# A change to a kernel

A Trainium2 kernel in Tile for eight cores. Each change is traced through the code before it is run; then its result is given, and at the end why.

## The inputs

From the reference program:

~~~python
D_MODEL = 2048
BATCH = 1
SEQ = 256
DEPTH = 1
MLA_HEADS = 16
MLA_QK_DIM = 128
MLA_V_DIM = 128
MLA_Q_RANK = 512
MLA_KV_RANK = 256
IDX_HEADS = 16
IDX_DIM = 64
IDX_TOPK_MAX = 256
Q_BLOCK = 128
GLA_HEADS = 4
GLA_KEY_DIM = D_MODEL // 2
GLA_VAL_DIM = D_MODEL
GLA_GATE_RANK = 16
GLA_GATE_TAU = 16.0
GLA_CHUNK = 64
FFN_HIDDEN = -(-8 * D_MODEL // (3 * 256)) * 256
N_MIXERS = 2
DEEPNORM_ALPHA = (2 * DEPTH) ** 0.25
DEEPNORM_BETA = (8 * DEPTH) ** -0.25
NORM_EPS = 1e-5
kernel_name = "hybrid_dsa_gla_deepnorm"
_drawn_inputs = setup_float32
def setup_float32(seed: int = 0) -> dict:
    key = jax.random.key(0)
    ks = iter(jax.random.split(key, 64))
    def nrm(shape, scale):
        return jax.random.normal(next(ks), shape, jnp.float32) * scale
    def gain(n):
        return 1.0 + nrm((n,), 0.02)
    D, F = D_MODEL, FFN_HIDDEN
    beta = DEEPNORM_BETA
    inp = {"x": nrm((BATCH, SEQ, D), 1.0)}
    inp["l0_w_in"] = nrm((D, MLA_Q_RANK + MLA_KV_RANK + IDX_DIM + IDX_HEADS), D ** -0.5)
    inp["l0_q_norm"] = gain(MLA_Q_RANK)
    inp["l0_kv_norm"] = gain(MLA_KV_RANK)
    inp["l0_w_uq"] = nrm((MLA_Q_RANK, MLA_HEADS * MLA_QK_DIM), MLA_Q_RANK ** -0.5)
    inp["l0_w_qidx"] = nrm((MLA_Q_RANK, IDX_HEADS * IDX_DIM), MLA_Q_RANK ** -0.5)
    inp["l0_w_uk"] = nrm((MLA_HEADS, MLA_QK_DIM, MLA_KV_RANK), MLA_KV_RANK ** -0.5)
    inp["l0_w_uv"] = nrm((MLA_HEADS, MLA_KV_RANK, MLA_V_DIM), MLA_KV_RANK ** -0.5)
    inp["l0_w_out"] = nrm((MLA_HEADS * MLA_V_DIM, D), beta * (MLA_HEADS * MLA_V_DIM) ** -0.5)
    inp["l0_ln1_g"] = gain(D)
    inp["l0_ln1_b"] = nrm((D,), 0.02)
    inp["l0_ffn_gate"] = nrm((D, F), D ** -0.5)
    inp["l0_ffn_up"] = nrm((D, F), D ** -0.5)
    inp["l0_ffn_down"] = nrm((F, D), beta * F ** -0.5)
    inp["l0_ln2_g"] = gain(D)
    inp["l0_ln2_b"] = nrm((D,), 0.02)
    inp["l1_w_in"] = nrm((D, 2 * GLA_KEY_DIM + 2 * GLA_VAL_DIM + GLA_GATE_RANK), D ** -0.5)
    inp["l1_w_gk_up"] = nrm((GLA_GATE_RANK, GLA_KEY_DIM), GLA_GATE_RANK ** -0.5)
    inp["l1_b_gk"] = nrm((GLA_KEY_DIM,), 0.1)
    inp["l1_head_norm"] = gain(GLA_VAL_DIM // GLA_HEADS)
    inp["l1_w_out"] = nrm((GLA_VAL_DIM, D), beta * GLA_VAL_DIM ** -0.5)
    inp["l1_ln1_g"] = gain(D)
    inp["l1_ln1_b"] = nrm((D,), 0.02)
    inp["l1_ffn_gate"] = nrm((D, F), D ** -0.5)
    inp["l1_ffn_up"] = nrm((D, F), D ** -0.5)
    inp["l1_ffn_down"] = nrm((F, D), beta * F ** -0.5)
    inp["l1_ln2_g"] = gain(D)
    inp["l1_ln2_b"] = nrm((D,), 0.02)
    return inp
def setup_float32(seed=0):
    import zlib
    import numpy as np
    out = dict(_drawn_inputs(seed))
    spreads = {}
    factors = {'l0_q_norm': 5.219,
     'l0_kv_norm': 8.0,
     'l0_ln1_g': 2.674,
     'l0_ln1_b': 2.734,
     'l0_ln2_g': 2.791,
     'l0_ln2_b': 2.75}
    for name, (base, spread) in spreads.items():
        noise = np.random.default_rng([zlib.crc32(name.encode()), seed]).standard_normal(out[name].shape)
        drawn = base * np.exp(spread * noise) if base else spread * noise
        out[name] = __import__('jax').numpy.asarray(drawn.astype(out[name].dtype))
    for name, factor in factors.items():
        out[name] = (out[name] * factor).astype(out[name].dtype)
    return out
def setup_inputs():
    return {k: jnp.asarray(v).astype(jnp.bfloat16) for k, v in setup_float32(0).items()}
~~~

## The kernel

This version passes the check below.

~~~python
from contextlib import ExitStack
import concourse.bass as bass
import concourse.masks as masks
from concourse import mybir
BF = mybir.dt.bfloat16
F32 = mybir.dt.float32
I32 = mybir.dt.int32
ACT = mybir.ActivationFunctionType
ALU = mybir.AluOpType
AX = mybir.AxisListType
ENG = mybir.EngineType
ALL = ("core_a", "core_b", "hbm")
EPS = 1e-5
ALPHA = 2.0 ** 0.25
NEG = -1.0e30
P = 106
def input_shard_spec():
    return {
        "l0_w_in": (None, ALL),
        "l0_w_uq": (None, ALL),
        "l0_w_uk": (ALL, None, None),
        "l0_w_uv": (ALL, None, None),
        "l0_w_out": (None, ALL),
        "l0_ffn_gate": (None, ALL),
        "l0_ffn_up": (None, ALL),
        "l0_ffn_down": (ALL, None),
    }
def kernel(tc, ins, outs):
    nc = tc.nc
    V, S, T, GP = nc.vector, nc.scalar, nc.tensor, nc.gpsimd
    out = outs[0]
    pid_v = nc.vector.partition_id()
    pid_s = nc.sync.partition_id()
    with ExitStack() as es:
        pool = es.enter_context(tc.sbuf_pool(name="sb", bufs=1))
        pp = es.enter_context(tc.psum_pool(name="ps", bufs=4))
        es_a = ExitStack()
        pool_a = es_a.enter_context(tc.sbuf_pool(name="sba", bufs=1))
        def sb(shape, dt, name):
            return pool.tile(shape, dt, name=name)
        def sa(shape, dt, name):
            return pool_a.tile(shape, dt, name=name)
        def bank(name, dt=F32):
            return pp.tile([128, 512 if dt == F32 else 1024], dt, name=name, tag="bank")
        def hold(name):
            return pp.tile([128, 512], F32, name=name, tag="hold", bufs=4)
        ld = nc.sync.dma_start
        OWN = sb([P, 8, 64], BF, "OWN")
        G = sb([P, 8, 512], BF, "G")
        GS = sb([128, 8, 4], F32, "GS")
        MK = sb([128, 4, 128], BF, "MK")
        O = {g: sb([128, 8, 2, n], BF, f"O{g}") for g, n in (("E", 64), ("A", 64), ("B", 128))}
        RG = {g: sb([128, 8, 2, n], BF, f"RG{g}") for g, n in (("E", 66), ("A", 64), ("B", 128))}
        SR = [sb([128, 8, 2], F32, f"SR{a}") for a in range(2)]
        RES = [sb([128, 256], BF, f"RES{a}") for a in range(2)]
        Y = [sb([128, 8, 256], BF, f"Y{a}") for a in range(2)]
        OU = [sb([128, 8, 256], BF, f"OU{a}") for a in range(2)]
        shared = [OWN, G, GS, MK] + list(O.values()) + list(RG.values()) + SR + RES + Y + OU
        cc = es.enter_context(
            tc.collective(
                replica_groups=[list(range(8))],
                shared_outs=[t[:] if t is not RG["E"] else t[:, :, :, 0:64] for t in shared],
                sems=len(shared) + 3,
            )
        )
        sems = list(cc.sems)
        es.enter_context(tc.manual_schedule(engines={ENG.PE, ENG.Pool, ENG.DVE, ENG.Activation, ENG.SP}))
        def bcast(dst, src, **kw):
            sem = sems.pop(0)
            inc = cc.remote_dma_broadcast_einops(dst, src, remote_sem=sem, **kw)
            cc.wait_inc(sem, inc, acquire=[dst])
        x_sb = sa([128, 2, 2, 1024], BF, "x_sb")
        xr = ins["x"][0].rearrange("(a p) d -> p a d", p=128)
        xh = ins["x"][0].rearrange("(a p) (h d) -> p a h d", p=128, h=2)
        wi = sa([128, 2, 8, P], BF, "wi")
        wir = ins["l0_w_in"].rearrange("(h p j) c -> p h j c", p=128, h=2)
        ld(out=x_sb[:, 0, 0], in_=xh[:, 0, 0])
        ld(out=wi[:, 0], in_=wir[:, 0])
        ld(out=x_sb[:, 0, 1], in_=xh[:, 0, 1])
        ld(out=wi[:, 1], in_=wir[:, 1])
        ld(out=x_sb[:, 1, 0], in_=xh[:, 1, 0])
        ld(out=x_sb[:, 1, 1], in_=xh[:, 1, 1])
        idb = sb([128, 128], BF, "idb")
        masks.make_identity(nc, idb[:])
        idf = sb([128, 128], F32, "idf")
        masks.make_identity(nc, idf[:])
        pi = sa([64, 4], I32, "pi")
        GP.iota(pi[:, 0:1], pattern=[[0, 1]], base=0, channel_multiplier=1)
        ui = sa([64, 240], I32, "ui")
        GP.iota(ui[:], pattern=[[1, 240]], base=-112, channel_multiplier=0)
        cm = sa([64, 64], BF, "cm")
        masks.make_causal_mask(nc, cm[:], mask_val=NEG)
        epsv = sb([128, 1], F32, "epsv")
        V.memset(epsv[:], EPS)
        dum = sb([128, 1], F32, "dum")
        rows = sa([1, 3, 848], BF, "rows")
        nc.scalar.dma_start(out=rows[:, 0, 0:512], in_=ins["l0_q_norm"].rearrange("(o n) -> o n", o=1))
        nc.scalar.dma_start(out=rows[:, 0, 512:768], in_=ins["l0_kv_norm"].rearrange("(o n) -> o n", o=1))
        S.activation(dum[:], epsv[:], ACT.Sqrt)
        junk = sb([128, 512], BF, "junk")
        V.memset(junk[:], 0.25)
        ones_b = sb([128, 1], BF, "ones_b")
        V.memset(ones_b[:], 1.0)
        V.memset(rows[:, 0, 768:848], 1.0)
        V.memset(rows[:, 1:3], 0.0)
        V.memset(rows[:, 1, 0:512], 1.0 / 512)
        V.memset(rows[:, 2, 512:768], 1.0 / 256)
        wq = sa([P, 5, 1024], BF, "wq")
        GP.memset(wq[64:P, 4, :], 0.0)
        wukn = sa([128, 2, 424], BF, "wukn")
        GP.memset(wukn[:], 0.0)
        wuq = sa([P, 5, 256], BF, "wuq")
        GP.memset(wuq[64:P, 4, :], 0.0)
        wuv = sa([P, 4, 2, 128], BF, "wuv")
        GP.memset(wuv[:, 0], 0.0)
        GP.memset(wuv[:, 3], 0.0)
        ld(out=wq[:, 0:4], in_=ins["l0_w_qidx"][0:424].rearrange("(r p) c -> p r c", p=P))
        ld(out=wq[0:88, 4], in_=ins["l0_w_qidx"][424:512])
        ld(out=wukn[:, :, 88:344], in_=ins["l0_w_uk"].rearrange("h d r -> d h r"))
        def warm(n, w=512):
            wp = bank("warm")
            for _ in range(n):
                T.matmul(wp[:, 0:w], junk[:, 0:128], junk[:, 0:w], start=True, stop=True)
        ones_f = sb([128, 128], F32, "ones_f")
        GP.memset(ones_f[:], 1.0)
        bdh = sa([128, 8, 64], BF, "bdh")
        bdl = sa([128, 8, 64], BF, "bdl")
        GP.memset(bdh[:], 0.0)
        GP.memset(bdl[:], 0.0)
        tm = sa([64, 65], F32, "tm")
        GP.memset(tm[:, 64:65], -1.0e29)
        warm(5)
        xT = sa([128, 2, 8, 256], BF, "xT")
        xv = x_sb[:].rearrange("p a h (q j) -> p a h j q", j=8)
        pj = [hold("pj0"), hold("pj1")]
        gcol = sa([P, 1], F32, "gcol")
        flg = sa([P, 2], BF, "flg")
        pay_o = sa([P, 8, 2, 2, 16], BF, "pay_o")
        pay = sa([P, 2, 256], BF, "pay")
        sq = sa([P, 256], BF, "sq")
        def x_tr(a, h):
            for j0, j1, eng in ((0, 5, V.tensor_copy), (5, 8, S.copy)):
                tp = bank("tp", BF)
                for j in range(j0, j1):
                    T.transpose(tp[:, (j - j0) * 128 : (j - j0) * 128 + 128], xv[:, a, h, j], idb[:])
                eng(
                    xT[:, h, j0:j1, a * 128 : a * 128 + 128],
                    tp[:, 0 : (j1 - j0) * 128].rearrange("p (j t) -> p j t", t=128),
                )
        def x_mm(a, h):
            for j in range(8):
                T.matmul(pj[a][:P, 0:128], wi[:, h, j], xT[:, h, j, a * 128 : a * 128 + 128], start=h == 0 and j == 0, stop=h == 1 and j == 7)
        def pay_own(a):
            pv = pj[a][:P, 0:128].rearrange("p (s t) -> p s t", t=16)
            S.mul(pay_o[:, :, 0, a], pv, gcol[:])
            V.scalar_tensor_tensor(out=pay_o[:, :, 1, a], in0=pv, scalar=gcol[:], in1=pay_o[:, :, 0, a], op0=ALU.mult, op1=ALU.subtract)
        def pay_nat(a):
            for l, eng in ((0, S.copy), (1, V.tensor_copy)):
                eng(pay[:, l, a * 128 : a * 128 + 128].rearrange("p (s t) -> p s t", t=16), pay_o[:, :, l, a])
        swp = sa([64, 64], F32, "swp")
        hsel = sa([P, 4], BF, "hsel")
        gsel = sa([P, 4], BF, "gsel")
        with nc.allow_low_precision("0/1 masks"):
            V.tensor_reduce(out=hsel[:], in_=idf[:P, 90:106].rearrange("p (i a) -> p a i", a=4), axis=AX.X, op=ALU.add)
            V.tensor_reduce(out=gsel[:], in_=idf[:P, 90:106].rearrange("p (g i) -> p g i", g=4), axis=AX.X, op=ALU.add)
        s0 = sa([128, 32], F32, "s0")
        V.tensor_reduce(out=s0[:], in_=idf[:].rearrange("p (q c) -> p c q", q=4), axis=AX.X, op=ALU.add)
        ksel = sa([P, 2, 64], BF, "ksel")
        V.tensor_copy(ksel[:, 0], idf[:P, 26:90])
        V.tensor_copy(ksel[:, 1], idf[:P, 26:90])
        rown_ = sa([1, 3, P], BF, "rown_")
        V.tensor_copy(rown_[:], rows[:, :, bass.ds(pid_v * P, P)])
        x_tr(0, 0)
        warm(5, 128)
        V.tensor_scalar(out=pi[:, 1:2], in0=pi[:, 0:1], scalar1=15, scalar2=None, op0=ALU.bitwise_and)
        V.tensor_scalar(out=pi[:, 2:3], in0=pi[:, 0:1], scalar1=16, scalar2=None, op0=ALU.bitwise_and)
        V.tensor_scalar(out=pi[:, 3:4], in0=pi[:, 0:1], scalar1=32, scalar2=None, op0=ALU.bitwise_and)
        pf = sa([64, 4], F32, "pf")
        V.tensor_copy(pf[:], pi[:])
        V.tensor_scalar(out=pf[:, 0:1], in0=pf[:, 2:3], scalar1=-8.0, scalar2=None, op0=ALU.mult)
        V.scalar_tensor_tensor(out=pf[:, 0:1], in0=pf[:, 3:4], scalar=4.0, in1=pf[:, 0:1], op0=ALU.mult, op1=ALU.add)
        V.tensor_tensor(out=pf[:, 0:1], in0=pf[:, 0:1], in1=pf[:, 1:2], op=ALU.subtract)
        x_mm(0, 0)
        x_tr(0, 1)
        gps = bank("gps")
        for i in range(3):
            T.matmul(gps[:P, i : i + 1], rown_[0:1, i], ones_b[0:1, 0:1], start=True, stop=True)
        V.tensor_copy(gcol[:], gps[:P, 0:1])
        V.tensor_copy(flg[:], gps[:P, 1:3])
        warm(3, 128)
        wdm = sa([64, 240], F32, "wdm")
        V.tensor_copy(wdm[:], ui[:])
        V.tensor_scalar(out=wdm[:], in0=wdm[:], scalar1=pf[:, 0:1], scalar2=0.0, op0=ALU.add, op1=ALU.is_gt)
        bia = sa([64, 128], F32, "bia")
        V.tensor_scalar(out=bia[:], in0=wdm[:, bass.ds(pid_v * (-16) + 112, 128)], scalar1=NEG, scalar2=None, op0=ALU.mult)
        x_mm(0, 1)
        x_tr(1, 0)
        x_tr(1, 1)
        x_mm(1, 0)
        pay_own(0)
        x_mm(1, 1)
        pay_own(1)
        pay_nat(0)
        bcast(OWN[:], pay_o[:].rearrange("p s l a t -> p s (l a t)"), rearrange="R p S f -> S p R f")
        pay_nat(1)
        bcast(G[:], pay[:].rearrange("p l t -> p (l t)"), repeat="R p f -> S p R f")
        for a in range(2):
            S.activation(sq[:, a * 128 : a * 128 + 128], pj[a][:P, 0:128], ACT.Square)
        warm(4, 128)
        stp = bank("stp")
        for a in range(2):
            T.matmul(stp[:, 2 * a : 2 * a + 2], sq[:, a * 128 : a * 128 + 128], flg[:], start=True, stop=True)
        spay = sa([128, 4], F32, "spay")
        V.tensor_copy(spay[:], stp[:, 0:4])
        V.tensor_copy(swp[:, 0:32], idf[:64, 32:64])
        V.tensor_copy(swp[:, 32:64], idf[:64, 0:32])
        c8 = sa([8, 8, 16], BF, "c8")
        V.tensor_copy(c8[:], idf[0:8, 0:8].unsqueeze(2).broadcast_to([8, 8, 16]))
        eq16 = sa([128, 16], F32, "eq16")
        V.tensor_reduce(out=eq16[:], in_=idf[:].rearrange("p (c q) -> p q c", c=8), axis=AX.X, op=ALU.add)
        bones = sb([128, 8, 16], F32, "bones")
        V.tensor_scalar(out=bones[:], in0=eq16[:].unsqueeze(1).broadcast_to([128, 8, 16]), scalar1=1.0 / 2048, scalar2=None, op0=ALU.mult)
        idn = sb([128, 128], BF, "idn")
        V.tensor_scalar(out=idn[:], in0=idf[:], scalar1=-1.0, scalar2=None, op0=ALU.mult)
        bcast(GS[:], spay[:], repeat="R p f -> S p R f")
        xo = sa([128, 2, 256], BF, "xo")
        lnrow = sa([16, 2, 128], BF, "lnrow")
        lnown = sa([2, 2, 128], BF, "lnown")
        ln2r = sa([8, 2, 256], BF, "ln2r")
        wo = sb([128, 16, 256], BF, "wo")
        wor = ins["l0_w_out"].rearrange("(h p) c -> p h c", p=128)
        gu = sb([128, 16, 1408], BF, "gu")
        gr = ins["l0_ffn_gate"].rearrange("(j p) c -> p j c", p=128)
        ur = ins["l0_ffn_up"].rearrange("(j p) c -> p j c", p=128)
        wd = sb([128, 6, 2048], BF, "wd")
        dr = ins["l0_ffn_down"]
        def ld_g(c0, c1, k0, k1):
            d0 = c0 - 64 if c0 >= 64 else 640 + c0
            ld(out=gu[:, k0:k1, d0 : d0 + c1 - c0], in_=gr[:, k0:k1, c0:c1])
        def ld_u(c0, c1, k0, k1):
            ld(out=gu[:, k0:k1, 704 + c0 : 704 + c1], in_=ur[:, k0:k1, c0:c1])
        def hold_g(c, k):
            GP.memset(gu[0:1, k, c : c + 1], 0.0)
        GP.memset(wuq[0:1, 0, 0:1], 0.0)
        ld(out=wuq[:, 0:4], in_=ins["l0_w_uq"][0:424].rearrange("(r p) c -> p r c", p=P))
        ld(out=wuq[0:88, 4], in_=ins["l0_w_uq"][424:512])
        uv = ins["l0_w_uv"].rearrange("h r v -> r h v")
        ld(out=wuv[88:106, 0], in_=uv[0:18])
        ld(out=wuv[:, 1], in_=uv[18:124])
        ld(out=wuv[:, 2], in_=uv[124:230])
        ld(out=wuv[0:26, 3], in_=uv[230:256])
        for k in range(0, 12, 4):
            ld_g(64, 448, k, k + 4)
            ld_u(0, 448, k, k + 4)
            if k == 4:
                ld(out=lnrow[:, 0], in_=ins["l0_ln1_g"].rearrange("(j p) -> j p", p=128))
                ld(out=lnrow[:, 1], in_=ins["l0_ln1_b"].rearrange("(j p) -> j p", p=128))
                ld(out=lnown[:, 0], in_=ins["l0_ln1_g"][bass.ds(pid_s * 256, 256)].rearrange("(j p) -> j p", p=128))
                ld(out=lnown[:, 1], in_=ins["l0_ln1_b"][bass.ds(pid_s * 256, 256)].rearrange("(j p) -> j p", p=128))
                ld(out=ln2r[:, 0], in_=ins["l0_ln2_g"].rearrange("(c n) -> c n", c=8))
                ld(out=ln2r[:, 1], in_=ins["l0_ln2_b"].rearrange("(c n) -> c n", c=8))
                ld(out=xo[:], in_=xr[:, :, bass.ds(pid_s * 256, 256)])
        for i in range(2):
            ld(out=wo[:, 8 * i : 8 * i + 8], in_=wor[:, 8 * i : 8 * i + 8])
        wl = sa([P, 2, 4, 32], BF, "wl")
        for l in range(2):
            GP.tensor_tensor(
                out=wl[:, l],
                in0=OWN[:, 7, l * 32 : l * 32 + 32].unsqueeze(1).broadcast_to([P, 4, 32]),
                in1=hsel[:].unsqueeze(2).broadcast_to([P, 4, 32]),
                op=ALU.mult,
            )
        wuk = sa([P, 4, 2, 128], BF, "wuk")
        for hh in range(2):
            tp = bank("tpk", BF)
            for r in range(4):
                T.transpose(tp[:P, r * 128 : r * 128 + 128], wukn[:, hh, r * P : r * P + P], idb[:])
            S.copy(wuk[:, :, hh], tp[:P, 0:512].rearrange("p (r d) -> p r d", r=4))
        qi = [hold("qi0"), hold("qi1")]
        for b in range(2):
            for mm in range(4):
                m = 4 * b + mm
                for l in range(2):
                    for r in range(5):
                        T.matmul(qi[b][:, mm * 32 : mm * 32 + 32], wq[:, r, m * 128 : m * 128 + 128], OWN[:, r, l * 32 : l * 32 + 32], start=mm == 0 and l == 0 and r == 0, stop=l == 1 and r == 4, skip_group_check=True)
            if b == 0:
                wcp = hold("wcp")
                for l in range(2):
                    T.matmul(wcp[:, 0:4], wl[:, l].rearrange("p a t -> p (a t)"), gsel[:], start=l == 0, stop=l == 1)
            qv = qi[b][:, 0:128].rearrange("p (m t) -> p m t", m=4)
            ms = slice(4 * b, 4 * b + 4)
            V.tensor_copy(bdh[0:64, ms, 0:32], qv[0:64])
            V.tensor_copy(bdh[64:128, ms, 32:64], qv[64:128])
            for e in range(2):
                ps, cs = slice(64 * e, 64 * e + 64), slice(32 * e, 32 * e + 32)
                V.tensor_tensor(out=bdl[ps, ms, cs], in0=qv[ps], in1=bdh[ps, ms, cs], op=ALU.subtract)
        kxp = bank("kxp")
        T.matmul(kxp[:, 0:512], ksel[:].rearrange("p a d -> p (a d)"), G[:, 7], start=True, stop=True)
        kx = sa([128, 512], BF, "kx")
        S.copy(kx[:], kxp[:])
        wsel = sa([128, 4, 32], F32, "wsel")
        V.tensor_tensor(
            out=wsel[:],
            in0=s0[:].unsqueeze(1).broadcast_to([128, 4, 32]),
            in1=wcp[:, 0:4].unsqueeze(2).broadcast_to([128, 4, 32]),
            op=ALU.mult,
        )
        kps, qps = [], []
        def k_mm(hh, n0, n1):
            if n0 == 0:
                kps.append(hold("kp"))
            for n in range(n0, n1):
                T.matmul(kps[hh][:, 0:256], wuk[:, n // 2, hh], G[:, 4 + n // 2, n % 2 * 256 : n % 2 * 256 + 256], start=n == 0, stop=n == 7)
        ss = sa([128, 2, 2], F32, "ss")
        rsd = sa([128, 2, 2], F32, "rsd")
        scq = sa([128, 2], F32, "scq")
        dg = sa([128, 2, 128], F32, "dg")
        k_mm(0, 0, 4)
        rls = []
        def lg_mm(g):
            lg = bank("lg")
            for mm in range(2):
                m = 2 * g + mm
                o_ = lg[64 * mm : 64 * mm + 64, 0:256]
                T.matmul(o_, bdh[:, m], kx[:, 0:256], start=True, stop=False)
                T.matmul(o_, bdh[:, m], kx[:, 256:512], start=False, stop=False)
                T.matmul(o_, bdl[:, m], kx[:, 0:256], start=False, stop=True)
            rl = sa([128, 256], F32, f"rl{g}")
            rls.append(rl)
            if g % 2 == 0:
                S.activation(rl[:], lg[:, 0:256], ACT.Relu)
            else:
                V.tensor_scalar(out=rl[:], in0=lg[:, 0:256], scalar1=0.0, scalar2=None, op0=ALU.max)
        sc = hold("sc")
        def sc_mm(g):
            for h in range(2):
                T.matmul(sc[:, h * 32 : h * 32 + 32], rls[g][:, h * 128 : h * 128 + 128], wsel[:, g], start=g == 0 and h == 0, stop=g == 3, skip_group_check=True)
        V.tensor_reduce(out=ss[:].rearrange("p a c -> p (a c)"), in_=GS[:].rearrange("p r c -> p c r"), axis=AX.X, op=ALU.add)
        lg_mm(0)
        S.activation(rsd[:], ss[:], ACT.Sqrt, bias=epsv[:])
        lg_mm(1)
        sc_mm(0)
        lg_mm(2)
        sc_mm(1)
        lg_mm(3)
        V.reciprocal(rsd[:], rsd[:])
        sc_mm(2)
        for a in range(2):
            S.mul(dg[:, a], idf[:], rsd[:, a, 1:2])
        k_mm(0, 4, 8)
        kr = sa([128, 2, 256], F32, "kr")
        S.copy(kr[:, 0], kps[0][:, 0:256])
        sc_mm(3)
        scs = sa([128, 64], F32, "scs")
        V.tensor_copy(scs[:], sc[:, 0:64])
        wt = bank("wt")
        T.transpose(wt[0:64, 0:128], scs[:], idf[:])
        W = sa([64, 128], F32, "W")
        V.tensor_tensor(out=W[:], in0=wt[0:64, 0:128], in1=bia[:], op=ALU.add)
        Wk = sa([64, 128], F32, "Wk")
        mx = sa([64, 64], F32, "mx")
        for i in range(8):
            src = W if i == 0 else Wk
            V.max(mx[:, 8 * i : 8 * i + 8], src[:])
            if i < 7:
                V.match_replace(out=Wk[:], in_to_replace=mx[:, 8 * i : 8 * i + 8], in_values=src[:], imm_value=-3.0e30)
        V.tensor_scalar(out=scq[:], in0=rsd[:, :, 0], scalar1=128.0 ** -0.5, scalar2=None, op0=ALU.mult)
        qh = sa([128, 2, 256], BF, "qh")
        ql = sa([128, 2, 256], BF, "ql")
        kh = sa([128, 2, 256], BF, "kh")
        kl = sa([128, 2, 256], BF, "kl")
        rkp = bank("rkp")
        for a in range(2):
            T.matmul(rkp[:, a * 128 : a * 128 + 128], ones_f[:], dg[:, a], start=True, stop=True)
        rk = sa([128, 256], F32, "rk")
        S.copy(rk[:], rkp[:, 0:256])
        k_mm(1, 0, 8)
        S.copy(kr[:, 1], kps[1][:, 0:256])
        for hh in range(2):
            GP.tensor_tensor(out=kr[:, hh], in0=kr[:, hh], in1=rk[:], op=ALU.mult)
        S.activation(dum[:], rsd[:, 0, 0:1], ACT.Exp)
        for hh in range(2):
            qp = hold("qp")
            n = 0
            for r in range(5):
                for l in range(2):
                    T.matmul(qp[:, 0:256], wuq[:, r, hh * 128 : hh * 128 + 128], G[:, r, l * 256 : l * 256 + 256], start=n == 0, stop=n == 9)
                    n += 1
            S.copy(qh[:, hh], qp[:, 0:256])
            qps.append(qp)
            S.copy(kh[:, hh], kr[:, hh])
            GP.tensor_tensor(out=kl[:, hh], in0=kr[:, hh], in1=kh[:, hh], op=ALU.subtract)
        vv = sa([128, 2, 2, 128], BF, "vv")
        def v_mm(a):
            vp = bank("vp")
            for r in range(4):
                T.matmul(vp[:, 0:256], G[:, 4 + r, a * 128 : a * 128 + 128], wuv[:, r].rearrange("p h v -> p (h v)"), start=r == 0, stop=r == 3)
            S.mul(vv[:, a].rearrange("p h v -> p (h v)"), vp[:, 0:256], rsd[:, a, 1:2])
        sw = bank("sw")
        T.matmul(sw[0:64, 0:64], swp[:], mx[:], start=True, stop=True)
        v_mm(0)
        v_mm(1)
        V.tensor_tensor(out=tm[:, 0:63], in0=sw[0:64, 62::-1], in1=mx[:, 0:63], op=ALU.min)
        V.tensor_tensor(out=tm[:, 63:64], in0=sw[0:64, 63:64], in1=mx[:, 63:64], op=ALU.max)
        thr = sa([64, 1], F32, "thr")
        V.tensor_reduce(out=thr[:], in_=tm[:], axis=AX.X, op=ALU.max)
        mneg = sa([64, 128], BF, "mneg")
        V.tensor_scalar(out=mneg[:], in0=W[:], scalar1=thr[:], scalar2=NEG, op0=ALU.is_lt, op1=ALU.mult)
        bcast(MK[:], mneg[:], repeat="R (j p) s -> S (R p) j s", sizes={"j": 4})
        hold_g(0, 12)
        ld_g(64, 448, 12, 16)
        ld_u(0, 448, 12, 16)
        for a in range(2):
            T.matmul(qps[a][:, 0:256], idn[:], qh[:, a], start=False, stop=True, skip_group_check=True)
            S.copy(ql[:, a], qps[a][:, 0:256])
        GR = {"E": (0, 64, 0, 64), "A": (64, 64, 64, 128), "B": (128, 128, 0, 256)}
        sps = {}
        for g, (t0, nt, pb, n) in GR.items():
            sp = hold(f"sp{g}")
            sps[g] = sp[pb : pb + nt, 0 : 2 * n].rearrange("p (h s) -> p h s", h=2)
            for hh in range(2):
                T.matmul(sps[g][:, hh], qh[:, hh, t0 : t0 + nt], kh[:, hh, 0:n], start=hh == 0, stop=False, skip_group_check=True)
                T.matmul(sps[g][:, hh], qh[:, hh, t0 : t0 + nt], kl[:, hh, 0:n], start=False, stop=False, skip_group_check=True)
                T.matmul(sps[g][:, hh], ql[:, hh, t0 : t0 + nt], kh[:, hh, 0:n], start=False, stop=False, skip_group_check=True)
                if g == "E":
                    T.matmul(sps[g][:, hh], idb[0:64, 0:64], cm[:], start=False, stop=hh == 1, skip_group_check=True)
        tpl = bank("tpl", BF)
        for i in range(2):
            T.transpose(tpl[:, i * 16 : i * 16 + 16], lnrow[:, i], idb[0:16, 0:16])
            T.transpose(tpl[:, 32 + i * 2 : 34 + i * 2], lnown[:, i], idb[0:2, 0:2])
        tpx = bank("tpx", BF)
        for m in range(2):
            for a in range(2):
                T.transpose(tpx[:, m * 256 + a * 128 : m * 256 + a * 128 + 128], xo[:, a, m * 128 : m * 128 + 128], idb[:])
        gb = sb([128, 16, 2], BF, "gb")
        lno = sb([128, 2, 2], F32, "lno")
        lna = sb([128, 2, 2], F32, "lna")
        xg = sb([128, 2, 256], F32, "xg")
        xres = sb([128, 2, 256], F32, "xres")
        nab = sb([128, 2, 6, 2], F32, "nab")
        g2b2 = sb([128, 2, 256], BF, "g2b2")
        def vecs():
            S.copy(lno[:].rearrange("p i m -> p (i m)"), tpl[:, 32:36])
            S.mul(lna[:].rearrange("p i m -> p (i m)"), tpl[:, 32:36], ALPHA)
            S.copy(gb[:], tpl[:, 0:32].rearrange("p (i k) -> p k i", i=2))
            for m in range(2):
                S.mul(xg[:, m], tpx[:, m * 256 : m * 256 + 256], lna[:, 0, m : m + 1])
            S.mul(xres[:], tpx[:, 0:512].rearrange("p (m t) -> p m t", m=2), ALPHA)
            S.copy(RG["E"][:, :, :, 64:66], gb[:].rearrange("p (r m) c -> p r m c", m=2))
        mxa, nb, su, rs, pe, tpp, pT, op = {}, {}, {}, {}, {}, {}, {}, {}
        for g, (t0, nt, pb, n) in GR.items():
            ps = slice(pb, pb + nt)
            mxa[g] = sa([128, 2], F32, f"mxa{g}")[ps]
            nb[g] = sa([128, 2], F32, f"nb{g}")[ps]
            su[g] = sa([128, 2], F32, f"su{g}")[ps]
            rs[g] = sa([128, 2], F32, f"rs{g}")[ps]
            pe[g] = [sa([128, n], BF, f"pe{g}{hh}")[ps] for hh in range(2)]
            pT[g] = sa([128, 2, max(n // 128, 1), nt], BF, f"pT{g}")
        def sm_mask(g):
            t0, nt, pb, n = GR[g]
            a = t0 // 128
            mkv = MK[:].rearrange("p (h a) s -> p a h s", a=2)[:, a, 0 : a + 1]
            for hh in range(2):
                T.matmul(sps[g][:, hh].rearrange("p (h s) -> p h s", h=a + 1), idb[:, pb : pb + nt], mkv, start=False, stop=hh == 1, skip_group_check=True)
        def sm_max(g):
            V.tensor_reduce(out=mxa[g], in_=sps[g], axis=AX.X, op=ALU.max)
        def sm_nb(g):
            t0, nt, pb, n = GR[g]
            a = t0 // 128
            V.tensor_scalar(out=nb[g], in0=mxa[g], scalar1=scq[pb : pb + nt, a : a + 1], scalar2=-1.0, op0=ALU.mult, op1=ALU.mult)
        def sm_exp(g):
            t0, nt, pb, n = GR[g]
            a = t0 // 128
            for hh in range(2):
                S.activation(pe[g][hh], sps[g][:, hh], ACT.Exp, bias=nb[g][:, hh : hh + 1], scale=scq[pb : pb + nt, a : a + 1], accum_out=su[g][:, hh : hh + 1])
        def sm_div(g, hh):
            V.reciprocal(rs[g][:, hh : hh + 1], su[g][:, hh : hh + 1])
            V.tensor_scalar(out=pe[g][hh], in0=pe[g][hh], scalar1=rs[g][:, hh : hh + 1], scalar2=None, op0=ALU.mult)
        def sm_tr(g, hh):
            t0, nt, pb, n = GR[g]
            tpp[g, hh] = bank("tpp", BF)
            w = min(n, 128)
            for s_ in range(max(n // 128, 1)):
                T.transpose(tpp[g, hh][0:w, s_ * nt : s_ * nt + nt], pe[g][hh][:, s_ * 128 : s_ * 128 + w], idb[pb : pb + nt, pb : pb + nt])
        def sm_pt(g, hh, eng):
            t0, nt, pb, n = GR[g]
            w = min(n, 128)
            eng(pT[g][0:w, hh].rearrange("p s t -> p (s t)"), tpp[g, hh][0:w, 0 : max(n // 128, 1) * nt])
        def sm_pv(g, hh):
            t0, nt, pb, n = GR[g]
            w = min(n, 128)
            ns = max(n // 128, 1)
            if hh == 0:
                op[g] = bank("op")
            for s_ in range(ns):
                T.matmul(op[g][:, hh * nt : hh * nt + nt], vv[0:w, s_, hh], pT[g][0:w, hh, s_], start=s_ == 0, stop=s_ == ns - 1)
        def sm_out(g, eng):
            nt = GR[g][1]
            oa = sa([128, 2, nt], BF, f"oo{g}")
            eng(oa[:], op[g][:, 0 : 2 * nt].rearrange("p (h t) -> p h t", h=2))
            bcast(O[g][:], oa[:], repeat="R p h f -> S p R h f")
        rw = sb([128, 2, 256], BF, "rw")
        r2 = sb([128, 2, 256], BF, "r2")
        mps = {}
        def w_mm(g):
            nt = GR[g][1]
            mps[g] = [bank("mp0"), bank("mp1")]
            for m in range(2):
                for h in range(16):
                    T.matmul(mps[g][m][:, 0:nt], wo[:, h, m * 128 : m * 128 + 128], O[g][:, h // 2, h % 2], start=h == 0, stop=h == 15)
        def rg_ev(g):
            t0, nt, pb, n = GR[g]
            rg = sb([128, 2, nt], BF, f"rg{g}")
            for m in range(2):
                V.scalar_tensor_tensor(out=rg[:, m], in0=mps[g][m][:, 0:nt], scalar=lno[:, 0, m : m + 1], in1=xg[:, m, t0 : t0 + nt], op0=ALU.mult, op1=ALU.add)
            bcast(RG[g][:, :, :, 0:nt], rg[:], repeat="R p m f -> S p R m f")
        def rw_ev(g):
            t0, nt, pb, n = GR[g]
            for m in range(2):
                V.tensor_tensor(out=rw[:, m, t0 : t0 + nt], in0=mps[g][m][:, 0:nt], in1=xres[:, m, t0 : t0 + nt], op=ALU.add)
            S.activation(r2[:, :, t0 : t0 + nt], rw[:, :, t0 : t0 + nt], ACT.Square)
        def stats(a):
            st = bank("st")
            for c, src in ((0, rw), (1, r2)):
                for m in range(2):
                    T.matmul(st[:, c : c + 1], src[:, m, a * 128 : a * 128 + 128], ones_b[:], start=m == 0, stop=m == 1)
            sl = sb([128, 2], F32, f"sl{a}")
            V.tensor_copy(sl[:], st[:, 0:2])
            bcast(SR[a][:], sl[:], repeat="R p f -> S p R f")
        sm_max("E")
        sm_nb("E")
        sm_exp("E")
        sm_mask("A")
        sm_mask("B")
        warm(3, 128)
        sm_max("A")
        for hh in range(2):
            sm_div("E", hh)
            sm_tr("E", hh)
        sm_nb("A")
        sm_exp("A")
        for hh in range(2):
            sm_pt("E", hh, V.tensor_copy)
            sm_pv("E", hh)
        sm_out("E", S.copy)
        hold_g(384, 0)
        ld_g(448, 704, 0, 8)
        vecs()
        sm_div("A", 0)
        sm_tr("A", 0)
        sm_div("A", 1)
        sm_tr("A", 1)
        for hh in range(2):
            sm_pt("A", hh, V.tensor_copy)
            sm_pv("A", hh)
        sm_out("A", V.tensor_copy)
        sm_max("B")
        sm_nb("B")
        sm_exp("B")
        gp2 = bank("gp2")
        T.matmul(gp2[:], c8[:].rearrange("p a b -> p (a b)"), ln2r[:].rearrange("p i n -> p (i n)"), start=True, stop=True)
        S.copy(g2b2[:], gp2[:].rearrange("p (i n) -> p i n", i=2))
        warm(8, 128)
        w_mm("E")
        rg_ev("E")
        for hh in range(2):
            sm_div("B", hh)
            sm_tr("B", hh)
        sm_pt("B", 0, V.tensor_copy)
        sm_pt("B", 1, S.copy)
        for hh in range(2):
            sm_pv("B", hh)
        sm_out("B", S.copy)
        rw_ev("E")
        S.activation(dum[:], su["B"][:, 0:1], ACT.Sqrt)
        hold_g(384, 8)
        ld_g(448, 704, 8, 16)
        w_mm("A")
        rg_ev("A")
        rw_ev("A")
        hold_g(1152, 0)
        ld_u(448, 704, 0, 8)
        ld_u(448, 704, 8, 16)
        ld_g(0, 64, 0, 16)
        ld(out=wd[0:64, 5], in_=dr[0:64])
        for q in range(4):
            ld(out=wd[:, 0:5, 512 * q : 512 * q + 512], in_=dr[64:704, 512 * q : 512 * q + 512].rearrange("(k p) c -> p k c", p=128))
        es_a.close()
        pool_b = es.enter_context(tc.sbuf_pool(name="sbb", bufs=1, reuse_waits="tile"))
        def sc_(shape, dt, name, bufs=1):
            return pool_b.tile(shape, dt, name=name, tag=name, bufs=bufs)
        hT = sc_([128, 6, 256], BF, "hT")
        lnb = []
        def ln1(a):
            su = sc_([128, 2], F32, f"lsu{a}")
            V.tensor_reduce(out=su[:], in_=SR[a][:].rearrange("p r c -> p c r"), axis=AX.X, op=ALU.add)
            V.tensor_scalar(out=su[:], in0=su[:], scalar1=1.0 / 2048, scalar2=None, op0=ALU.mult)
            nv = sc_([128, 2], F32, f"lnv{a}")
            V.scalar_tensor_tensor(out=nv[:, 0:1], in0=su[:, 0:1], scalar=su[:, 0:1], in1=su[:, 1:2], op0=ALU.mult, op1=ALU.subtract)
            S.activation(nv[:, 0:1], nv[:, 0:1], ACT.Sqrt, bias=epsv[:], scale=-1.0)
            V.reciprocal(nv[:, 0:1], nv[:, 0:1])
            V.tensor_scalar(out=nv[:, 1:2], in0=su[:, 0:1], scalar1=nv[:, 0:1], scalar2=-1.0, op0=ALU.mult, op1=ALU.mult)
            d2 = sc_([128, 2, 128], F32, f"d2{a}")
            for c in range(2):
                V.tensor_scalar(out=d2[:, c], in0=idf[:], scalar1=nv[:, c : c + 1], scalar2=None, op0=ALU.mult)
            return d2
        def ln1_bc(a, d2):
            bp = bank("bp")
            T.matmul(bp[:, 0:256], ones_f[:], d2[:].rearrange("p c t -> p (c t)"), start=True, stop=True)
            bc = sc_([128, 2, 128], F32, f"bc{a}")
            S.copy(bc[:], bp[:, 0:256].rearrange("p (c t) -> p c t", c=2))
            lnb.append(bc)
        accs = {}
        def gate_mm(g, i):
            if g != "A":
                accs[g, i] = hold("acc")
            acc = accs[g, i] if g != "A" else accs["E", i]
            w, o0 = {"E": (66, 0), "A": (64, 132), "B": (128, 0)}[g]
            for part in range(2 if i < 5 else 1):
                c0 = 768 * part + i * 128
                for k in range(16):
                    T.matmul(acc[:, o0 + part * w : o0 + part * w + w], gu[:, k, c0 : c0 + 128], RG[g][:, k // 2, k % 2], start=k == 0, stop=k == 15)
        def gate_ev(a, i):
            bc = lnb[a]
            ts = slice(a * 128, a * 128 + 128)
            n = 2 if i < 5 else 1
            t_ = sc_([128, 2, 128], F32, "t_", 3)
            if a == 0:
                acc = accs["E", i]
                av = acc[:, 0 : n * 66].rearrange("p (c t) -> p c t", c=n)
                V.tensor_copy(nab[:, 0:n, i], av[:, :, 64:66])
                V.tensor_tensor(out=t_[:, 0:n, 0:64], in0=av[:, :, 0:64], in1=bc[:, 0:1, 0:64].broadcast_to([128, n, 64]), op=ALU.mult)
                av = acc[:, 132 : 132 + n * 64].rearrange("p (c t) -> p c t", c=n)
                V.tensor_tensor(out=t_[:, 0:n, 64:128], in0=av, in1=bc[:, 0:1, 64:128].broadcast_to([128, n, 64]), op=ALU.mult)
            else:
                av = accs["B", i][:, 0 : n * 128].rearrange("p (c t) -> p c t", c=n)
                V.tensor_tensor(out=t_[:, 0:n], in0=av, in1=bc[:, 0:1].broadcast_to([128, n, 128]), op=ALU.mult)
            for c in range(n):
                V.scalar_tensor_tensor(out=t_[:, c], in0=bc[:, 1], scalar=nab[:, c, i, 0:1], in1=t_[:, c], op0=ALU.mult, op1=ALU.add)
            sg = sc_([128, 128], F32, "sg", 3)
            if i < 5:
                S.activation(sg[:], t_[:, 0], ACT.Silu, bias=nab[:, 0, i, 1:2])
                V.scalar_tensor_tensor(out=hT[:, i, ts], in0=t_[:, 1], scalar=nab[:, 1, i, 1:2], in1=sg[:], op0=ALU.add, op1=ALU.mult)
            else:
                S.activation(sg[64:128], t_[0:64, 0], ACT.Silu, bias=nab[0:64, 0, 5, 1:2])
                V.scalar_tensor_tensor(out=hT[0:64, i, ts], in0=t_[64:128, 0], scalar=nab[64:128, 0, 5, 1:2], in1=sg[64:128], op0=ALU.add, op1=ALU.mult)
        def resid(a):
            ts = slice(a * 128, a * 128 + 128)
            bc = lnb[a]
            t1 = sc_([128, 2, 128], F32, "t1", 2)
            V.tensor_tensor(out=t1[:], in0=rw[:, :, ts], in1=bc[:, 0:1].broadcast_to([128, 2, 128]), op=ALU.mult)
            V.tensor_tensor(out=t1[:], in0=t1[:], in1=bc[:, 1:2].broadcast_to([128, 2, 128]), op=ALU.add)
            xb = sc_([128, 2, 128], BF, f"xb{a}")
            for m in range(2):
                S.activation(xb[:, m], t1[:, m], ACT.Identity, scale=lna[:, 0, m : m + 1], bias=lna[:, 1, m : m + 1])
            return xb
        def resid_send(a, xb):
            tp = bank("tpr", BF)
            for m in range(2):
                T.transpose(tp[:, m * 128 : m * 128 + 128], xb[:, m], idb[:])
            rso = sc_([128, 256], BF, f"rso{a}")
            V.tensor_copy(rso[:], tp[:, 0:256])
            bcast(RES[a][:], rso[:], rearrange="R (S p) n -> S (R p) n")
        yss = [sc_([128, 2048], BF, f"ys{a}") for a in range(2)]
        yps = {}
        def down(a, q, k0, k1):
            if k0 == 0:
                yps[q] = bank("yp")
            yp = yps[q]
            for k in range(k0, k1):
                n = 128 if k < 5 else 64
                T.matmul(yp[:], hT[0:n, k, a * 128 : a * 128 + 128], wd[0:n, k, q * 512 : q * 512 + 512], start=k == 0, stop=k == 5)
            if k1 == 6:
                ys = yss[a]
                h0 = q * 512
                V.tensor_copy(ys[:, h0 : h0 + 256], yp[:, 0:256])
                S.copy(ys[:, h0 + 256 : h0 + 512], yp[:, 256:512])
        def ysend(a, c0, c1):
            bcast(
                Y[a][16 * c0 : 16 * c1],
                yss[a][:, c0 * 256 : c1 * 256].rearrange("p (c n) -> p c n", n=256),
                rearrange="R (S p) c n -> S (c p) R n",
            )
        zst = {}
        def zsum(a):
            z = bank("z")
            T.matmul(z[:, 0:256], idb[:], RES[a][:], start=True, stop=False)
            for r in range(8):
                T.matmul(z[:, 0:256], idb[:], Y[a][:, r], start=False, stop=r == 7)
            st = sc_([128, 2], F32, f"st{a}")
            zs = sc_([128, 256], F32, f"zs{a}")
            zq = sc_([128, 256], F32, f"zq{a}")
            V.tensor_scalar(out=zs[:], in0=z[:, 0:256], scalar1=1.0, scalar2=0.0, op0=ALU.mult, op1=ALU.add, accum_out=st[:, 0:1])
            V.scalar_tensor_tensor(out=zq[:], in0=zs[:], scalar=1.0, in1=zs[:], op0=ALU.mult, op1=ALU.mult, accum_out=st[:, 1:2])
            zst[a] = (st, zs)
        def ln2(a):
            st, zs = zst[a]
            mz = bank("mz")
            T.matmul(mz[:, 0:2], bones[:].rearrange("p a b -> p (a b)"), st[:], start=True, stop=True)
            m2 = sc_([128, 4], F32, f"m2{a}")
            V.tensor_scalar(out=m2[:, 0:2], in0=mz[:, 0:2], scalar1=-1.0, scalar2=None, op0=ALU.mult)
            V.scalar_tensor_tensor(out=m2[:, 2:3], in0=m2[:, 0:1], scalar=m2[:, 0:1], in1=m2[:, 1:2], op0=ALU.mult, op1=ALU.add)
            S.activation(m2[:, 3:4], m2[:, 2:3], ACT.Sqrt, bias=epsv[:], scale=-1.0)
            V.scalar_tensor_tensor(out=zs[:], in0=zs[:], scalar=m2[:, 0:1], in1=g2b2[:, 0], op0=ALU.add, op1=ALU.mult)
            V.reciprocal(m2[:, 3:4], m2[:, 3:4])
            zo = sc_([128, 256], BF, f"zo{a}")
            V.scalar_tensor_tensor(out=zo[:], in0=zs[:], scalar=m2[:, 3:4], in1=g2b2[:, 1], op0=ALU.mult, op1=ALU.add)
            return zo
        def finish(a, zo, c0, c1, q_):
            bcast(OU[a][:, c0:c1], zo[16 * c0 : 16 * c1], repeat="R (c p) n -> S (R p) c n", sizes={"c": c1 - c0})
            q_.dma_start(
                out=out[0, a * 128 : a * 128 + 128, 256 * c0 : 256 * c1],
                in_=OU[a][:, c0:c1].rearrange("p c n -> p (c n)"),
            )
        gate_mm("E", 0)
        stats(0)
        d20 = ln1(0)
        S.activation(dum[:], d20[:, 0, 0:1], ACT.Silu)
        gate_mm("E", 1)
        w_mm("B")
        rg_ev("B")
        rw_ev("B")
        gate_mm("E", 2)
        ln1_bc(0, d20)
        stats(1)
        gate_mm("A", 0)
        gate_ev(0, 0)
        gate_mm("A", 1)
        gate_ev(0, 1)
        gate_mm("A", 2)
        gate_ev(0, 2)
        for i in range(3, 6):
            gate_mm("E", i)
            gate_mm("A", i)
            gate_ev(0, i)
        gate_mm("B", 0)
        d21 = ln1(1)
        S.activation(dum[:], d21[:, 0, 0:1], ACT.Silu)
        gate_mm("B", 1)
        ln1_bc(1, d21)
        gate_ev(1, 0)
        gate_ev(1, 1)
        xbs = [resid(0), resid(1)]
        down(0, 0, 0, 6)
        down(0, 1, 0, 6)
        for a in range(2):
            resid_send(a, xbs[a])
        down(0, 2, 0, 6)
        down(0, 3, 0, 6)
        ysend(0, 0, 8)
        for i in range(2, 6):
            gate_mm("B", i)
            gate_ev(1, i)
            if i == 3:
                zsum(0)
                zo0 = ln2(0)
                S.activation(dum[:], zst[0][1][:, 0:1], ACT.Silu)
                finish(0, zo0, 0, 8, nc.sync)
        down(1, 0, 0, 5)
        down(1, 1, 0, 5)
        down(1, 0, 5, 6)
        down(1, 1, 5, 6)
        ysend(1, 0, 4)
        down(1, 2, 0, 6)
        ysend(1, 4, 6)
        down(1, 3, 0, 6)
        ysend(1, 6, 8)
        S.activation(dum[:], yss[1][:, 2047:2048], ACT.Sqrt, scale=0.0, bias=epsv[:])
        zsum(1)
        zo1 = ln2(1)
        finish(1, zo1, 0, 4, nc.sync)
        finish(1, zo1, 4, 8, nc.scalar)
~~~

## The check

Each version is built for the chip and then run in the instruction-level simulator with its race detector on. The run must end, and the outputs must be finite and agree with the reference within bounds. A version can fail by a data race, a semaphore race, a deadlock, NaN or inf, wrong values, a read of memory that it has not written, or a refusal by the build. The simulator fills memory that was never written with NaN and refuses most reads of bytes that still belong to an earlier tile. Tile gives a tile its slot at its first write; tiles of one tag take their slots in the order in which the code first writes them, while other ready work may be reordered; a deadlock over slots is found when the kernel is built.

## Change 1, to the kernel above

~~~diff
--- before.py
+++ after.py
@@ -396,10 +396,10 @@
             for r in range(4):
                 T.matmul(vp[:, 0:256], G[:, 4 + r, a * 128 : a * 128 + 128], wuv[:, r].rearrange("p h v -> p (h v)"), start=r == 0, stop=r == 3)
             S.mul(vv[:, a].rearrange("p h v -> p (h v)"), vp[:, 0:256], rsd[:, a, 1:2])
+        v_mm(0)
+        v_mm(1)
         sw = bank("sw")
         T.matmul(sw[0:64, 0:64], swp[:], mx[:], start=True, stop=True)
-        v_mm(0)
-        v_mm(1)
         V.tensor_tensor(out=tm[:, 0:63], in0=sw[0:64, 62::-1], in1=mx[:, 0:63], op=ALU.min)
         V.tensor_tensor(out=tm[:, 63:64], in0=sw[0:64, 63:64], in1=mx[:, 63:64], op=ALU.max)
         thr = sa([64, 1], F32, "thr")
@@ -439,14 +439,23 @@
         xres = sb([128, 2, 256], F32, "xres")
         nab = sb([128, 2, 6, 2], F32, "nab")
         g2b2 = sb([128, 2, 256], BF, "g2b2")
-        def vecs():
+        def vecs0():
             S.copy(lno[:].rearrange("p i m -> p (i m)"), tpl[:, 32:36])
             S.mul(lna[:].rearrange("p i m -> p (i m)"), tpl[:, 32:36], ALPHA)
-            S.copy(gb[:], tpl[:, 0:32].rearrange("p (i k) -> p k i", i=2))
             for m in range(2):
                 S.mul(xg[:, m], tpx[:, m * 256 : m * 256 + 256], lna[:, 0, m : m + 1])
+        def vecs1():
+            S.copy(gb[:], tpl[:, 0:32].rearrange("p (i k) -> p k i", i=2))
+            S.copy(RG["E"][:, :, :, 64:66], gb[:].rearrange("p (r m) c -> p r m c", m=2))
             S.mul(xres[:], tpx[:, 0:512].rearrange("p (m t) -> p m t", m=2), ALPHA)
-            S.copy(RG["E"][:, :, :, 64:66], gb[:].rearrange("p (r m) c -> p r m c", m=2))
+        def ld_c2(i, h=True):
+            k = 4 * (i % 4)
+            if h:
+                hold_g(384 if i < 4 else 1152, k)
+            if i < 4:
+                ld_g(448, 704, k, k + 4)
+            else:
+                ld_u(448, 704, k, k + 4)
         mxa, nb, su, rs, pe, tpp, pT, op = {}, {}, {}, {}, {}, {}, {}, {}
         for g, (t0, nt, pb, n) in GR.items():
             ps = slice(pb, pb + nt)
@@ -543,48 +552,42 @@
             sm_pt("E", hh, V.tensor_copy)
             sm_pv("E", hh)
         sm_out("E", S.copy)
-        hold_g(384, 0)
-        ld_g(448, 704, 0, 8)
-        vecs()
+        ld_c2(0)
         sm_div("A", 0)
         sm_tr("A", 0)
         sm_div("A", 1)
         sm_tr("A", 1)
+        sm_max("B")
+        vecs0()
         for hh in range(2):
             sm_pt("A", hh, V.tensor_copy)
             sm_pv("A", hh)
+        sm_nb("B")
         sm_out("A", V.tensor_copy)
-        sm_max("B")
-        sm_nb("B")
+        ld_c2(1)
         sm_exp("B")
         gp2 = bank("gp2")
         T.matmul(gp2[:], c8[:].rearrange("p a b -> p (a b)"), ln2r[:].rearrange("p i n -> p (i n)"), start=True, stop=True)
-        S.copy(g2b2[:], gp2[:].rearrange("p (i n) -> p i n", i=2))
-        warm(8, 128)
         w_mm("E")
+        sm_div("B", 0)
         rg_ev("E")
-        for hh in range(2):
-            sm_div("B", hh)
-            sm_tr("B", hh)
+        ld_c2(2)
+        sm_div("B", 1)
+        sm_tr("B", 0)
+        sm_tr("B", 1)
+        vecs1()
         sm_pt("B", 0, V.tensor_copy)
         sm_pt("B", 1, S.copy)
+        w_mm("A")
         for hh in range(2):
             sm_pv("B", hh)
         sm_out("B", S.copy)
+        ld_c2(3)
+        rg_ev("A")
+        S.activation(dum[:], su["B"][:, 0:1], ACT.Sqrt)
         rw_ev("E")
-        S.activation(dum[:], su["B"][:, 0:1], ACT.Sqrt)
-        hold_g(384, 8)
-        ld_g(448, 704, 8, 16)
-        w_mm("A")
-        rg_ev("A")
         rw_ev("A")
-        hold_g(1152, 0)
-        ld_u(448, 704, 0, 8)
-        ld_u(448, 704, 8, 16)
-        ld_g(0, 64, 0, 16)
-        ld(out=wd[0:64, 5], in_=dr[0:64])
-        for q in range(4):
-            ld(out=wd[:, 0:5, 512 * q : 512 * q + 512], in_=dr[64:704, 512 * q : 512 * q + 512].rearrange("(k p) c -> p k c", p=128))
+        S.copy(g2b2[:], gp2[:].rearrange("p (i n) -> p i n", i=2))
         es_a.close()
         pool_b = es.enter_context(tc.sbuf_pool(name="sbb", bufs=1, reuse_waits="tile"))
         def sc_(shape, dt, name, bufs=1):
@@ -685,6 +688,8 @@
         def zsum(a):
             z = bank("z")
             T.matmul(z[:, 0:256], idb[:], RES[a][:], start=True, stop=False)
+            if a == 1:
+                warm(6)
             for r in range(8):
                 T.matmul(z[:, 0:256], idb[:], Y[a][:, r], start=False, stop=r == 7)
             st = sc_([128, 2], F32, f"st{a}")
@@ -714,15 +719,23 @@
             )
         gate_mm("E", 0)
         stats(0)
-        d20 = ln1(0)
-        S.activation(dum[:], d20[:, 0, 0:1], ACT.Silu)
+        ld_c2(4)
+        for i in range(5, 8):
+            ld_c2(i, False)
         gate_mm("E", 1)
         w_mm("B")
         rg_ev("B")
         rw_ev("B")
+        d20 = ln1(0)
+        S.activation(dum[:], d20[:, 0, 0:1], ACT.Silu)
         gate_mm("E", 2)
+        stats(1)
+        GP.memset(gu[0:1, 0, 640:641], 0.0)
+        ld_g(0, 64, 0, 16)
+        ld(out=wd[0:64, 5], in_=dr[0:64])
+        for q in range(4):
+            ld(out=wd[:, 0:5, 512 * q : 512 * q + 512], in_=dr[64:704, 512 * q : 512 * q + 512].rearrange("(k p) c -> p k c", p=128))
         ln1_bc(0, d20)
-        stats(1)
         gate_mm("A", 0)
         gate_ev(0, 0)
         gate_mm("A", 1)
@@ -733,6 +746,7 @@
             gate_mm("E", i)
             gate_mm("A", i)
             gate_ev(0, i)
+        xbs = [resid(0)]
         gate_mm("B", 0)
         d21 = ln1(1)
         S.activation(dum[:], d21[:, 0, 0:1], ACT.Silu)
@@ -740,13 +754,13 @@
         ln1_bc(1, d21)
         gate_ev(1, 0)
         gate_ev(1, 1)
-        xbs = [resid(0), resid(1)]
+        xbs.append(resid(1))
         down(0, 0, 0, 6)
         down(0, 1, 0, 6)
+        down(0, 2, 0, 6)
+        down(0, 3, 0, 6)
         for a in range(2):
             resid_send(a, xbs[a])
-        down(0, 2, 0, 6)
-        down(0, 3, 0, 6)
         ysend(0, 0, 8)
         for i in range(2, 6):
             gate_mm("B", i)
~~~

### Trace

1. The diff, in order.
 - `sw` moves behind `v_mm(0)`, `v_mm(1)`: order of first writes in PSUM tag "bank".
 - `vecs` splits into `vecs0` (lno, lna, xg; reads `tpl`, `tpx`) and `vecs1` (gb, `RG["E"]` columns 64:66, xres; last reads of `tpl`, `tpx`). `ld_c2` is added: memset hold and quarter loads of `gu`.
 - The softmax, projection and `w_mm` section is reordered. `S.copy(g2b2...)`, the only reader of `gp2`, moves from right behind its matmul to the end. `warm(8, 128)` goes. `w_mm("A")` now precedes `rw_ev("E")`.
 - The `gu` and `wd` loads move past `es_a.close()`.
 - `zsum(1)` gains `warm(6)`.
 - `d20`, `stats(1)`, the loads, `resid(0)`, and `down` versus `resid_send` are reordered.

2. First hunk. The V ops read `sw` after it, and `mx` is finished before it. The `vp` banks are released by `S.mul(vv...)`, which needs `rsd` only. `wt` and `rkp` have readers earlier in the text. With 4 slots nothing here waits on something later. It closes on those readers.

3. `ld_c2` indices. i=0..3 gives k = 0, 4, 8, 12. `hold_g(384, k)` writes `gu[0:1, k, 384:385]`; `ld_g(448, 704, ...)` lands at d0 = 384, width 256, ending at 640. i=4..7 gives `ld_u(448, 704, ...)` at 1152..1408. `ld_g(0, 64, 0, 16)` lands at 640..704, and the new memset names 640:641. All lie inside 1408 columns and 16 k. The first gate reader of the late columns is `gate_mm("E", 3)` (c0 = 384, 1152), written after all of `ld_c2`; i=5 reads 640..768, also after `ld_g(0, 64)`. `down` reads `wd` after its loads. It closes by text order, and Tile makes the semaphores.

4. `vecs1` and `RG["E"]`. The columns 64:66 are written after the `bcast` into 0:64. Could the S copy waiting on that broadcast block a bank? `S.copy(gb...)` stands ahead of it and releases `tpl`; the reader `gate_mm("E", 0)` stands after both. The byte ranges within a row are disjoint. No block from this line by itself.

5. Names. `rg_ev("E")` reads `lno`, `xg`, which `vecs0` writes earlier. `rw_ev` reads `xres`, which `vecs1` writes earlier. `g2b2` is first read in `ln2`, later. The last reads of `pool_a` tiles (`su["B"]`, `pe`, `ln2r`, `c8`) precede `es_a.close()`. It closes.

6. Banks through the middle. `pp` has `bufs=4` and `bank` uses `tag="bank"`, so mp0, mp1, gp2, tpp, op, tpl, tpx all share four slots. `hold` has its own four, and 8 banks are all of PSUM. A slot frees after a tile's last access. `manual_schedule` names PE, Pool, DVE, Activation and SP, so each engine takes its instructions as written.
 First writes on T from `tpl`: tpl, tpx, warm, tppE0, tppE1, opE, tppA0, tppA1, opA, gp2, mp0E, mp1E, tppB0, tppB1, mp0A, mp1A, opB.
 `tpl` and `tpx` are held until `vecs1`. tppE0, tppE1 use the other two; opE takes tppE0's after `sm_pt("E", 0)`; tppA0 takes tppE1's; tppA1 takes opE's after `sm_out("E")`. opA takes tppA0's after `sm_pt("A", 0)`. gp2 takes tppA1's after `sm_pt("A", 1)`; mp0E takes opA's after `sm_out("A")`.
 Now tpl, tpx, gp2, mp0E fill the four. Does mp1E stall? `S.copy(gb...)` comes on S after `sm_exp("B")`, and neither needs mp1E. tpl frees and mp1E takes its slot.

7. Next trip: tpx, gp2, mp0E, mp1E are live. tppB0 needs tpx's slot, freed by `S.mul(xres...)` in `vecs1`. If `RG["E"]`'s copy waits for the broadcast, the broadcast needs `rg_ev("E")`, which needs only mp0E and mp1E, both already written. So tppB0 runs. tppB1 waits for `sm_pt("B", 0)` on V, which reads tppB0 only. It runs too. `sm_pt("B", 1)` then frees the slot again.

8. `w_mm("A")`: live are gp2, mp0E, mp1E; one slot is free. mp0A takes it: 16 matmuls. mp1A then needs a slot. Who can free one?
 - gp2: only `S.copy(g2b2[:], ...)`, written after `rw_ev("A")`. On S it stands behind `sm_out("B", S.copy)`, which reads `op["B"]`, written by T behind mp1A, and behind the `S.activation(r2...)` of `rw_ev("A")`.
 - mp0E, mp1E: their last reads are `rw_ev("E")`, `V.tensor_tensor(... in0=mps[g][m] ...)`. On V this stands behind `rg_ev("A")`, whose m=1 trip reads mps["A"][1], that is mp1A.
 - mp0A: last read in `rw_ev("A")`, later still.
 So T waits in `w_mm("A")` at m=1 for V or S, V waits in `rg_ev("A")` for that same matmul, and S waits in `sm_out("B")` for T. This is a closed cycle. Even with mp1A placed, opB would be another demand behind it: gp2, mpE twice, mpA twice and opB make 6 tiles for 4 slots.

9. Was the same order open before? There gp2 was copied at once, and `rw_ev("E")` stood before `w_mm("A")`, so mpE was free before mp0A was first written. The moved lines are exactly what remove that. Could the cycle open if DVE ran `rw_ev("E")` ahead of `rg_ev("A")`? The operands would be ready (`xres` from `vecs1`), so a free scheduler could do that; but DVE is in the manual list, which leaves the text order.

10. Remaining places. `zsum(1)`: z holds one bank, `warm(6)` takes another and has no reader, and its `junk` is in `sb`. The yp banks are freed by their two copies. `xbs` has two entries before `resid_send`. `resid(0)` has `lnb[0]`. `d20` after `rw_ev("B")` still precedes `ln1_bc(0, d20)`. The `st` banks are freed by `V.tensor_copy(sl...)`. Nothing there fails on its own.

11. Weighing. The loads, indices and names close. One fault stands: with gp2 and both mpE tiles kept live past `w_mm("A")`, the fourth slot goes to mp0A, and mp1A can be served only by reads that wait on mp1A. It holds for any timing as long as DVE and Activation keep the written order, and it would be met at the build, where slots are assigned. The forecast is a deadlock over the "bank" slots; the remaining doubt is whether the manual list lets `rw_ev("E")` move forward.

Verdict before the run: it deadlocks (chance of passing: 10 in 100).

### Result

The version deadlocked.

~~~text
concourse.bass_interp.DeadlockException: Deadlock detected!
Tile mp1_860 (needed by I-877, InstMatmult from kernel.py::519) is waiting for a slot of tag 'bank' of pool 'ps' (bufs=4); all of that tag's slots are held by gp2_801, mp0_803, mp0_859, mp1_804.
If the tiles on a line above must be live at the same time, raise bufs= for their tag or give some of them another tag.
Core 0, ins I-878, InstMatmult from kernel.py::519 deadlocked waiting for instruction I-877, InstMatmult from kernel.py::519 to start in instruction I-878
Core 0, ins I-879, InstMatmult from kernel.py::519 deadlocked waiting for instruction I-878, InstMatmult from kernel.py::519 to start in instruction I-879
Core 0, ins I-887, InstMatmult from kernel.py::519 deadlocked waiting for instruction I-886, InstMatmult from kernels/tile_own_f
~~~

## Trying a fix

Step 8 found this cycle: mp1_860 is mp1 of `w_mm("A")`, and gp2_801, mp0_803, mp1_804 and mp0_859 hold its four slots. A repair can release one before mp1_860; copying gp2 right after `vecs1()` does, and keeps `rg_ev("A")` ahead of `rw_ev("E")`.

~~~diff
--- before.py
+++ after.py
@@ -577,4 +577,5 @@
         sm_tr("B", 1)
         vecs1()
+        S.copy(g2b2[:], gp2[:].rearrange("p (i n) -> p i n", i=2))
         sm_pt("B", 0, V.tensor_copy)
         sm_pt("B", 1, S.copy)
@@ -588,5 +589,4 @@
         rw_ev("E")
         rw_ev("A")
-        S.copy(g2b2[:], gp2[:].rearrange("p (i n) -> p i n", i=2))
         es_a.close()
         pool_b = es.enter_context(tc.sbuf_pool(name="sbb", bufs=1, reuse_waits="tile"))
~~~

With gp2 released, both mp tiles of A fit beside the two of E. opB then needs a fifth slot: `rw_ev("E")` frees mp0E on DVE after `rg_ev("A")`, whose matmuls precede opB, so no cycle returns. Both `tppB` tiles are released by their `sm_pt` copies. No space is added. The remaining risk is a fault hidden later, in the moved loads, the late write of `RG["E"]` columns 64:66 or `warm(6)`. Chance of passing: 86 in 100.

The patched version passed the check.

The run confirms the cause and that one earlier release is enough; opB gets its slot with `rw_ev("E")` still behind `rg_ev("A")`. It was not run on a chip. The patch cures the fault for the check. It gives up the late copy of `g2b2`, which now stands ahead of `sm_pt("B", 1, S.copy)` on Activation. Moving `rw_ev("E")` ahead of `rg_ev("A")` is another place to mend.

## Why change 1 failed

A "bank" tile keeps its slot until its last access has finished, the tag has four slots in `pp`, and each engine in the `manual_schedule` list keeps its written order. The code and the build's message decide this. Before the change, `S.copy(g2b2[:], ...)` followed its matmul at once, and the DVE reads of `rw_ev("E")` stood ahead of `rg_ev("A")`, so neither release waited for the second output of `w_mm("A")`.

On a chip. The build stops while the instructions are being ordered, so no program exists and nothing reaches a chip.

The trace in hindsight. The forecast was right. Step 8 decided it: its holders and its waiting tile are those of the message.

False or misleading words:
- Step 1, "The `gu` and `wd` loads move past `es_a.close()`": `ld_c2(0)` to `ld_c2(3)`, the gate quarters of `gu`, stay ahead of it.
- Step 2, "needs `rsd` only": the `S.mul` also reads `vp`, so it waits for the `v_mm` matmuls.
- Step 7, "needs only mp0E and mp1E": `rg_ev("E")` also reads `lno` and `xg` and stands behind `sm_div("B", 0)` on DVE.
- Step 8, "6 tiles for 4 slots": the count alone is no deadlock. In the patched version five tiles still compete for the four slots, and it passed, because once mp1A is written `rg_ev("A")` and then `rw_ev("E")` can run and free a slot for opB.
- Step 9, "so mpE was free before mp0A was first written": the written order does not give this across engines. What it does give is that the DVE reads of `rw_ev("E")` did not wait for `w_mm("A")`.

None of these touches the cycle. The result settles the doubt of steps 9 and 11: `rw_ev("E")` was not moved forward.

To carry over. When a change under a manual schedule moves a tile's last reader later, or another tile's first write of the same tag earlier, list the live tiles of that tag at each affected first write. Where they fill the tag's slots, check that at least one of them can be released: nothing that its remaining accesses wait for, through data, through slots and the order in which a tag's tiles take them, or through the written order of any engine, may lead back to the first write that needs the slot.
